# A change to a kernel

A Trainium2 kernel in Tile. Each change is traced through the code before it is run; then its result is given, and at the end why.

## The inputs

From the reference program:

~~~python
D_MODEL = 1024
BATCH = 1
SEQ = 2048
DEPTH = 1
DEC_BATCH = 8
DEC_SEQ = 8
PAST_LEN = 16384
PAGE_SIZE = 128
D_SSM = D_MODEL
SSM_HEAD_DIM = 64
SSM_HEADS = D_SSM // SSM_HEAD_DIM
SSM_GROUPS = 2
SSM_STATE = 128
SSM_CONV = 4
SSM_CHUNK = 128
D_XBC = D_SSM + 2 * SSM_GROUPS * SSM_STATE
D_CONV = D_MODEL // 2
CONV_WIDTH = 31
D_POOL = D_MODEL // 2
POOL_WINDOWS = (2, 4, 8, 16)
POOL_GROUPS = 4
POOL_GROUP_DIM = D_POOL // POOL_GROUPS
POOL_BUF = 15
N_BRANCH = 3
IN_SIZES = (D_SSM, D_XBC, SSM_HEADS, 2 * D_CONV, D_CONV, D_POOL, D_POOL, N_BRANCH * D_MODEL)
D_IN = D_SSM + D_XBC + SSM_HEADS + 3 * D_CONV + 2 * D_POOL + N_BRANCH * D_MODEL
EPS = 1e-6
kernel_name = "hybrid_ssd_conformer_pool_step"
_first_inputs = setup_inputs
_narrow_inputs = setup_inputs
~~~

The reference program's inputs, by name, type and shape:

~~~text
x_prompt: float32 [1, 2048, 1024]
x_sample: float32 [8, 8, 1024]
state_ssm: float32 [1, 8, 16, 64, 128]
state_ssm_conv: float32 [1, 8, 3, 1536]
state_cf_conv: float32 [1, 8, 30, 512]
state_pool: float32 [1, 8, 15, 512]
norm_w: float32 [1, 1024]
w_in: float32 [1, 1024, 8208]
ssm_conv_w: float32 [1, 4, 1536]
ssm_conv_b: float32 [1, 1536]
ssm_dt_bias: float32 [1, 16]
ssm_a_log: float32 [1, 16]
ssm_d: float32 [1, 16]
ssm_norm_w: float32 [1, 1024]
cf_conv_w: float32 [1, 31, 512]
cf_conv_b: float32 [1, 512]
cf_ln_w: float32 [1, 512]
cf_ln_b: float32 [1, 512]
pool_mix_w: float32 [1, 4, 128, 128]
pool_scale: float32 [1, 512]
w_proj_a: float32 [1, 1024, 1024]
w_proj_b: float32 [1, 512, 1024]
w_proj_c: float32 [1, 512, 1024]
w_out: float32 [1, 1024, 1024]
final_norm_w: float32 [1024]
~~~

## The kernel

This version passes the check below. Parts that the changes do not touch are left out, as marked.

~~~python
import numpy as np
import concourse.bacc as bacc
import concourse.bass as bass
import concourse.bass_isa as bass_isa
import concourse.tile as tile
from concourse import mybir
# ... lines 7 to 12 stand in the diff
AX = mybir.AxisListType
PSUM = bass.MemoryType.PSUM
DRAM = bass.MemoryType.DRAM
P = 128
D = 1024
KD = 8
TP = 2048
TS = 64
NB = 8
TL = 8
T = TP + TS
H = 16
EPS = 1e-6
TB = [(0, 512), (512, 512), (1024, 512), (1536, 512), (2048, 64)]
CH = {"z": 0, "xbc": 4, "glu": 10, "gate_b": 14, "u": 16, "gate_c": 18, "ga": 20, "gb": 24, "gc": 28}
C_ID, C_TRI, C_ONE, C_TRIS, C_BLK, C_IND, C_COR, C_N = 0, 128, 256, 384, 448, 512, 520, 584
def trunk(tc, I, O):
    nc = tc.nc
    V, S, G, PE, DMA = nc.vector, nc.scalar, nc.gpsimd, nc.tensor, nc.sync
    MUL, ADD, SUB, MAX = ALU.mult, ALU.add, ALU.subtract, ALU.max
# ... lines 33 to 43 stand in the diff
    cst = cp.tile([P, C_N], F32, name="cst")
    DMA.dma_start(out=cst, in_=I["const"])
    ident, tri, ones = cst[:, C_ID:C_ID + P], cst[:, C_TRI:C_TRI + P], cst[:, C_ONE:C_ONE + P]
    tris, blks = cst[:TS, C_TRIS:C_TRIS + TS], cst[:TS, C_BLK:C_BLK + TS]
    ind = cst[:TS, C_IND:C_IND + NB]
    vec = cp.tile([P, I["vec"].shape[1]], F32, name="vec")
    DMA.dma_start(out=vec, in_=I["vec"])
# ... lines 51 to 56 left out
    cw = vcol(48).rearrange("p (c j) -> p c j", j=4)
    cbias = vcol(12)
# ... lines 59 to 68 left out
    DMA.dma_start(out=mixw, in_=I["mix"])
    def small(name, n=1, dt=F32):
        return smp.tile([P, n], dt, name=name, tag=f"sm{n}_{name}", bufs=4)
    def scale_of(m, extra=1.0, sfx=""):
        g = small("pr" + sfx)
        G.partition_all_reduce(g, m, P, bass_isa.ReduceOp.max)
        c = small("pc" + sfx)
        V.tensor_scalar(c, g, float(extra), 2.0 ** -100, op0=MUL, op1=MAX)
        p2 = small("p2" + sfx)
        V.tensor_scalar(p2.bitcast(I32), c.bitcast(I32), 0x7F800000, None, op0=ALU.bitwise_and)
        inv = small("inv" + sfx)
        V.tensor_scalar(inv, p2, 2.0 ** -14, None, op0=MUL)
        s = small("s" + sfx)
        V.reciprocal(s, inv)
        return s, inv
    def absmax(t, name):
        m = small(name)
        V.tensor_reduce(m, t, axis=AX.XY if len(t.shape) == 3 else AX.X, op=MAX, apply_absolute_value=True)
        return m
    def rstd_of(ss, n, cnt, eng, name):
        r = ss.shape[0]
        def sm(nm, dt=F32):
            return smp.tile([P, n], dt, name=nm, tag=f"rs{n}_{nm}", bufs=2)[:r]
        v, i1, y, a, b = sm("rv"), sm("ri", I32), sm("ry"), sm("ra"), sm("rb")
        V.tensor_scalar(v, ss, 1.0 / cnt, EPS, op0=MUL, op1=ADD)
        V.tensor_scalar(i1, v.bitcast(I32), 1, None, op0=ALU.logical_shift_right)
        V.tensor_scalar(y.bitcast(I32), i1, -1.0, float(0x5F3759DF), op0=MUL, op1=ADD)
        for it in range(3):
            eng.tensor_tensor(a, y, y, op=MUL)
            eng.scalar_tensor_tensor(b, a, -0.5, v, op0=MUL, op1=MUL)
            y2 = sm(f"ry{it}")
            eng.scalar_tensor_tensor(y2, b, 1.5, y, op0=ADD, op1=MUL)
            y = y2
        return y
    def bcast_cols(ps, cols, widths):
        o = 0
        for i, w in enumerate(widths):
            dg = smp.tile([P, P], F32, name="diag", tag="diag", bufs=2)
            V.tensor_scalar(dg[:w, :w], ident[:w, :w], cols[:w, i:i + 1], None, op0=MUL)
            PE.matmul(ps[:, o:o + w], ones[:w, :], dg[:w, :w], start=True, stop=True)
            o += w
    hs, hinv = scale_of(absmax(nw, "nwm"), extra=32.0, sfx="h")
    hs_c, hinv_c = cp.tile([P, 1], F32, name="hsc"), cp.tile([P, 1], F32, name="hinvc")
    V.tensor_copy(hs_c, hs)
    V.tensor_copy(hinv_c, hinv)
    nws = cp.tile([P, KD], F32, name="nws")
    V.tensor_scalar(nws, nw, hs_c, None, op0=MUL)
    ys, yinv = scale_of(absmax(snw, "snm"), extra=22.7, sfx="y")
    yinv_c = cp.tile([P, 1], F32, name="yinvc")
# ... lines 118 to 133 stand in the diff
        V.tensor_tensor(iv, inv, inv_act, op=MUL)
        return w, iv
    def stream(reqs, ahead=1):
        q = []
        it = iter(reqs)
        while True:
            while len(q) <= ahead:
                r = next(it, None)
                if r is None:
                    break
                q.append(load_w(*r))
# ... lines 145 to 205 stand in the diff
    ap_ = pool("xbc", 2)
    stc = sdp.tile([P, 12, 27], F32, name="stc")
    UE = 3 + TP + NB * (TL + 3)
    xbc_chunks = stream([(win[CH["xbc"] + c], KD, hinv_c) for c in range(6)])
    wdt, idt = load_w(I["w_dt"], KD, hinv_c, cols=H)
    for c in range(6):
        w, iv = next(xbc_chunks)
        for cc in range(2):
            cb = 2 * c + cc
            ue = ap_.tile([P, UE], F32, name="ue", tag="ue")
            us = ue[:, 3 + TP:].rearrange("p (b t) -> p b t", t=TL + 3)
            G.memset(ue[:, 0:3], 0.0)
# ... lines 218 to 224 stand in the diff
                    src = [ue[:, j + t0:j + t0 + n] for j in range(4)]
                    dst = ct
                else:
# ... lines 228 to 234 stand in the diff
                S.activation(so[:, :n], ct[:, :n], AF.Silu)
                DMA.dma_start(out=xbc_d[cb, :, t0:t0 + n], in_=so[:, :n])
            G.tensor_copy(stc[:, cb, 0:3], ue[:, TP:TP + 3])
            G.tensor_copy(stc[:, cb, 3:].rearrange("p (b t) -> p b t", t=3), us[:, :, TL:])
    DMA.dma_start(out=O["sconv"], in_=stc)
    NC = TP // P
    pdt = mmp.tile([P, 512], F32, name="pdt", tag="mm")
# ... lines 242 to 248 stand in the diff
            PE.matmul(o, hl, wdt[:, 0, k], start=False, stop=(k == KD - 1))
    ND = (NC + 1) * H
    def dtile(name):
        return sdp.tile([P, ND], F32, name=name)
    def cv(t):
        return t.rearrange("p (c h) -> p c h", h=H)
    dt, dtA, acum, dte = dtile("dt_"), dtile("dtA"), dtile("acum"), dtile("dte")
    etot = sdp.tile([P, NC * H], F32, name="etot")
# ... lines 257 to 264 left out
    S.activation(e, ax, AF.Exp, scale=-1.0)
    V.tensor_scalar(ax, e, 2.0, None, op0=ADD)
    V.reciprocal(t2, ax)
    V.tensor_tensor(tt, e, t2, op=MUL)
    V.tensor_tensor(t2, tt, tt, op=MUL)
# ... lines 270 to 272 left out
    V.scalar_tensor_tensor(q, q, 1.0, tt, op0=ADD, op1=MUL)
    V.tensor_scalar(xr, xr, 0.0, None, op0=MAX)
    V.scalar_tensor_tensor(dt, q, 2.0, xr, op0=MUL, op1=ADD)
# ... lines 276 to 280 left out
    for i in range(2):
        pa = mmt(P)
        PE.matmul(pa, dtA[:, i * P:(i + 1) * P], tri, start=True, stop=True)
        at = tp.tile([P, P], F32, name="at", tag="at", bufs=2)
        S.activation(at, pa, AF.Copy)
        DMA.dma_start(out=acT_d[i * P:(i + 1) * P], in_=at)
    pa = mmt(TS)
    PE.matmul(pa[:H], dtA[:TS, NC * H:ND], tris, start=True, stop=True)
    at = tp.tile([P, P], F32, name="at", tag="at", bufs=2)
    S.activation(at[:H, :TS], pa[:H], AF.Copy)
    DMA.dma_start(out=acTs_d, in_=at[:H, :TS])
# ... lines 292 to 299 stand in the diff
    S.activation(etot, pa[:, :NC * H], AF.Exp)
    V.tensor_tensor(dte[:, :NC * H], pa[:, :NC * H], acum[:, :NC * H], op=SUB)
    V.tensor_tensor(dte[:TS, NC * H:], pa[:TS, NC * H:], acum[:TS, NC * H:], op=SUB)
    S.activation(dte[:, :NC * H], dte[:, :NC * H], AF.Exp)
    S.activation(dte[:TS, NC * H:], dte[:TS, NC * H:], AF.Exp)
    dtm = tp.tile([P, NB, H], F32, name="dtm")
    V.tensor_tensor(dtm[:TS], dtA[:TS, NC * H:ND].unsqueeze(1).to_broadcast([TS, NB, H]),
                    ind.unsqueeze(2).to_broadcast([TS, NB, H]), op=MUL)
    pa = mmt(NB * H)
    PE.matmul(pa, ones[:TS], dtm[:TS].rearrange("p b h -> p (b h)"), start=True, stop=True)
    etos = sdp.tile([P, NB, H], F32, name="etos")
    S.activation(etos, pa.rearrange("p (b h) -> p b h", h=H), AF.Exp)
    tp.release()
    ap_.release()
    y_d = drp.tile([NC + 1, P, KD, P], F32, name="y_d")
    c_d = drp.tile([4, P, T], F32, name="c_d")
# ... lines 316 to 323 stand in the diff
    def ssd_chunk(c):
        L = P if c < NC else TS
        t0 = c * P
        cs = slice(c * H, (c + 1) * H)
        bc = ssp.tile([P, 4, P], F32, name="bc", tag="bc", bufs=2)[:, :, :L]
        DMA.dma_start(out=bc, in_=xbc_d[8:12, :, t0:t0 + L].rearrange("c p t -> p c t"))
        pt = ytile("tr", 2)
        bt = ssp.tile([P, 2, P], F32, name="bt", tag="bt", bufs=2)
# ... lines 332 to 335 left out
        cbm = ssp.tile([P, 2, P], F32, name="cbm", tag="cbm", bufs=2)[:, :, :L]
# ... lines 337 to 342 left out
        for g in range(2):
            R = ssp.tile([P, 8, P], F32, name="R", tag="R", bufs=2)[:, :, :L]
            R2 = ssp.tile([P, 4, P], F32, name="R2", tag="R2", bufs=2)[:, :, :L]
            if c < NC:
# ... lines 347 to 349 left out
            DMA.dma_start(out=R[:L], in_=rows.unsqueeze(0).to_broadcast([L, 8, L]))
            for hh in range(2):
                DMA.dma_start(out=R2[hh * 64:(hh + 1) * 64],
                              in_=rows.rearrange("(b two) l -> two b l", two=2)[hh].unsqueeze(0).to_broadcast([64, 4, L]))
# ... lines 354 to 362 stand in the diff
                PE.transpose(px[:L, b * P:(b + 1) * P], xc[:, b], ident)
            xd = ssp.tile([P, 8, 64], F32, name="xd", tag="xd", bufs=2)
            gs = slice(c * H + 8 * g, c * H + 8 * g + 8)
# ... lines 366 to 372 stand in the diff
                    PE.matmul(py[hh * 64:(hh + 1) * 64, b], xd[:L, 2 * b + hh], R[:L, 2 * b + hh], start=True, stop=True)
            S.activation(R2, R2, AF.Exp)
            y = ssp.tile([P, 4, P], F32, name="y", tag="y", bufs=2)[:, :, :L]
            for b in range(4):
                V.scalar_tensor_tensor(y[:, b], xc[:, b], dsk[:, 4 * g + b:4 * g + b + 1], py[:, b], op0=MUL, op1=ADD)
            sg = state[:, g * 512:(g + 1) * 512]
            if c < NC:
                if c > 0:
                    po = ytile("off")[:, :4 * L].rearrange("p (b l) -> p b l", b=4)
                    for b in range(4):
                        PE.matmul(po[:, b], state[:, (4 * g + b) * P:(4 * g + b + 1) * P], bc[:, 2 + g], start=True, stop=True)
                    V.tensor_tensor(R2, R2, po, op=MUL)
                    V.tensor_tensor(y, y, R2, op=ADD)
                DMA.dma_start(out=y_d[c, :, 4 * g:4 * g + 4], in_=y)
                pst = ytile("st")
# ... lines 388 to 394 stand in the diff
            else:
                yds.append((y, R2, xe))
        if c == NC - 1:
            DMA.dma_start(out=O["ssm_p"], in_=state)
        if c < NC:
# ... lines 400 to 414 stand in the diff
                V.tensor_tensor(sb[:, g * 512:(g + 1) * 512], sb[:, g * 512:(g + 1) * 512], pst, op=ADD)
            DMA.dma_start(out=O["ssm_s"][b], in_=sb)
        for g in range(2):
            y, R2, _ = yds[g]
            V.tensor_tensor(R2, R2, po[:, 4 * g:4 * g + 4], op=MUL)
            V.tensor_tensor(y, y, R2, op=ADD)
            DMA.dma_start(out=y_d[c, :, 4 * g:4 * g + 4, :TS], in_=y)
    def conv31(cb, bi):
        t0, n = TB[bi]
        acc = cvp.tile([P, 512], F32, name="acc", tag="acc", bufs=2)[:, :n]
        if bi < 4:
            vt = cvp.tile([P, 30 + 512], F32, name="vx", tag="vx", bufs=2)
            if bi == 0:
                G.memset(vt[:, :30], 0.0)
                DMA.dma_start(out=vt[:, 30:], in_=v_d[cb, :, :n])
            else:
                DMA.dma_start(out=vt, in_=v_d[cb, :, t0 - 30:t0 + n])
            src = [vt[:, j:j + n] for j in range(31)]
            dst = acc
        else:
            vt = cvp.tile([P, NB, TL + 30], F32, name="vs", tag="vx", bufs=2)
            DMA.dma_start(out=vt[:, :, :30], in_=I["st_cf"][cb])
            DMA.dma_start(out=vt[:, :, 30:], in_=v_d[cb, :, t0:t0 + n].rearrange("p (b t) -> p b t", t=TL))
            DMA.dma_start(out=O["cf_s"][cb], in_=vt[:, :, TL:])
            src = [vt[:, :, j:j + TL] for j in range(31)]
            dst = acc.rearrange("p (b t) -> p b t", t=TL)
        V.tensor_scalar(dst, src[30], fw[:, cb, 30:31], fb[:, cb:cb + 1], op0=MUL, op1=ADD)
        for j in range(30):
            V.scalar_tensor_tensor(dst, src[j], fw[:, cb, j:j + 1], dst, op0=MUL, op1=ADD)
        DMA.dma_start(out=c_d[cb, :, t0:t0 + n], in_=acc)
    PX = 15 + TP + NB * (TL + 15)
    def pool_group(g, wu, iu, wg, ig):
        cc = (g % 2) * P
        wdw = 2 ** (g + 1)
        ue = ucp.tile([P, PX], F32, name="pu", tag="pu", bufs=1)
        us = ue[:, 15 + TP:].rearrange("p (b t) -> p b t", t=TL + 15)
        G.memset(ue[:, :15], 0.0)
# ... lines 452 to 458 stand in the diff
                m = 15 + n
                sa = ucp.tile([P, 15 + 512], F32, name="sa", tag="sa", bufs=2)
                sb = ucp.tile([P, 15 + 512], F32, name="sb2", tag="sb2", bufs=2)
                def sl(x, a, b_):
# ... lines 463 to 465 left out
            else:
# ... lines 467 to 470 left out
                sb = ucp.tile([P, 15 + 512], F32, name="sb2", tag="sb2", bufs=2)[:, :NB * m].rearrange("p (b t) -> p b t", t=m)
# ... lines 472 to 476 left out
            for i in range(g + 1):
# ... lines 478 to 480 left out
                V.tensor_tensor(sl(y, lo, m), sl(x, lo, m), sl(x, lo - d_, m - d_), op=ADD)
                x = y
            if bi == 0:
                V.tensor_tensor(x[:, 15:31], x[:, 15:31], cst[:, C_COR + 16 * g:C_COR + 16 * (g + 1)], op=MUL)
# ... lines 485 to 492 stand in the diff
                PE.matmul(px, mixw[:, g], pm, start=True, stop=True)
            else:
                pmc = ucp.tile([P, TS], F32, name="pmc", tag="pmc", bufs=1)
                G.tensor_copy(pmc.rearrange("p (b t) -> p b t", t=TL), pm)
                PE.matmul(px, mixw[:, g], pmc, start=True, stop=True)
            V.scalar_tensor_tensor(sg, px, psc[:, g:g + 1], sg, op0=MUL, op1=MUL)
            DMA.dma_start(out=yc_d[g, :, t0:t0 + n], in_=sg)
        DMA.dma_start(out=O["pool_p"][g], in_=ue[:, TP:TP + 15])
        DMA.dma_start(out=O["pool_s"][g], in_=us[:, :, TL:])
    c_chunks = stream([(win[CH["u"]], KD, hinv_c), (win[CH["gate_c"]], KD, hinv_c),
                       (win[CH["u"] + 1], KD, hinv_c), (win[CH["gate_c"] + 1], KD, hinv_c)])
    for c in range(NC + 1):
        ssd_chunk(c)
    for half in range(2):
# ... lines 507 to 526 stand in the diff
        V.tensor_copy(iv, inv)
        S.activation(t16[:, 0], f, AF.Copy, scale=s)
# ... lines 529 to 539 stand in the diff
        pmu = lps.tile([P, 512], F32, name="pmu", tag="pmu", bufs=1)[:, :n]
# ... lines 541 to 550 stand in the diff
        for i in range(nt):
            PE.matmul(pv[:w, i:i + 1], sq[:, i * P:i * P + w], ones[:, 0:1], start=True, stop=True)
        rs = rstd_of(pv[:w, :nt], nt, 512, V, "l")
        rB = lps.tile([P, 512], F32, name="rBl", tag="rBl", bufs=1)
        bcast_cols(rB, rs, [w] * nt)
# ... lines 556 to 650 stand in the diff
        reqs += [(win[CH["ga"] + c], KD, hinv_c), (I["w_a"][c], KD, yinv_c)]
    a_chunks = stream(reqs)
    for c in range(4):
        (wg, ig), (wp_, ip) = next(a_chunks), next(a_chunks)
        for cc in range(2):
            j = 2 * c + cc
            for bi, (t0, n) in enumerate(TB):
# ... lines 658 to 727 stand in the diff
}
def host_arrays(i):
    f = {k: np.asarray(v) for k, v in i.items()}
    def chunks(w, c=256):
# ... lines 732 to 739 left out
    cw = f["ssm_conv_w"][0].T.reshape(12, P, 4).transpose(1, 0, 2).reshape(P, 48)
# ... lines 741 to 761 left out
    r = {
# ... lines 763 to 769 left out
        "st_ssm": np.ascontiguousarray(f["state_ssm"][0].transpose(0, 3, 1, 2).reshape(NB, P, D)),
        "st_sconv": cmaj(f["state_ssm_conv"][0]), "st_cf": cmaj(f["state_cf_conv"][0]), "st_pool": cmaj(f["state_pool"][0]),
    }
    return r
def kernel(**inputs):
    nc = bacc.Bacc("TRN2", target_bir_lowering=False, num_devices=1)
# ... lines 776 to 782 stand in the diff
    def heads(s):
        return s.reshape(*s.shape[:-2], P, H, 64).transpose(*range(s.ndim - 2), s.ndim - 1, s.ndim, s.ndim - 2)
    def tail(s):
        return np.ascontiguousarray(s.transpose(*range(2, s.ndim), 0, 1).reshape(*s.shape[2:], -1)[None])
    sc = o["sconv"].transpose(1, 0, 2)
    return (
        o["y"][:TP].reshape(1, TP, D), o["y"][TP:].reshape(NB, TL, D),
# ... lines 790 to 793 left out
~~~

## The check

Each version is built for the chip and then run in the instruction-level simulator with its race detector on. The run must end, and the outputs must be finite and agree with the reference within bounds. A version can fail by a data race, a semaphore race, a deadlock, NaN or inf, wrong values, a read of memory that it has not written, or a refusal by the build. The simulator fills memory that was never written with NaN and refuses most reads of bytes that still belong to an earlier tile. Tile gives a tile its slot at its first write; tiles of one tag take their slots in the order in which the code first writes them, while other ready work may be reordered; a deadlock over slots is found when the kernel is built.

## Change 1, to the kernel above

~~~diff
--- before.py
+++ after.py
@@ -7,6 +7,7 @@
 from concourse.bass_utils import run_bass_kernel_spmd
 F32 = mybir.dt.float32
 F16 = mybir.dt.float16
+BF16 = mybir.dt.bfloat16
 I32 = mybir.dt.int32
 AF = mybir.ActivationFunctionType
 ALU = mybir.AluOpType
@@ -33,11 +34,13 @@
     def pool(name, bufs=1, side="left", space=None, **kw):
         if space is not None:
             kw["space"] = space
+        if space != DRAM:
+            kw.setdefault("reuse_waits", "tile")
         return tc.alloc_tile_pool(name=name, bufs=bufs, side=side, **kw)
     cp = pool("const")
     hp = pool("hT", side="right")
     wsp = pool("wstage", 2)
-    w16p = pool("w16", 3)
+    w16p = pool("w16", 4)
     smp = pool("small", 4)
     drp = pool("dram", 1, space=DRAM)
     mmp = pool("mm", 3, space=PSUM)
@@ -118,16 +121,28 @@
     V.tensor_copy(yinv_c, yinv)
     snws = cp.tile([P, KD], F32, name="snws")
     V.tensor_scalar(snws, snw, ys, None, op0=MUL)
-    def load_w(src, nk, inv_act, cols=256):
-        st = wsp.tile([P, KD, 256], F32, name="wst", tag="wst")
-        st = st[:, :nk, :cols] if cols == 256 else st.rearrange("p k c -> p (k c)")[:, :nk * cols].rearrange(
-            "p (k c) -> p k c", c=cols)
-        DMA.dma_start(out=st, in_=src)
-        s, inv = scale_of(absmax(st, "wm"), sfx="w")
-        w = w16p.tile([P, 2, KD, 256], F16, name="w16", tag="w16") if cols == 256 else cp.tile(
-            [P, 2, KD, cols], F16, name="w16d")
-        S.activation(w[:, 0, :nk], st, AF.Copy, scale=s)
-        V.scalar_tensor_tensor(w[:, 1, :nk], st, s, w[:, 0, :nk], op0=MUL, op1=SUB)
+    def load_w(src, nk, inv_act, cols=256, dst=None):
+        if dst is not None:
+            w = dst
+        elif cols == 256:
+            w = w16p.tile([P, 2, KD, 256], F16, name="w16", tag="w16")
+        else:
+            w = cp.tile([P, 2, KD, cols], F16, name="w16d")
+        step = min(nk, max(4, 1024 // cols))
+        sts, m = [], None
+        for k in range(0, nk, step):
+            st = wsp.tile([P, 1024], F32, name="wst", tag="wst")[:, :step * cols].rearrange("p (k c) -> p k c", c=cols)
+            DMA.dma_start(out=st, in_=src[:, k:k + step])
+            mk = small(f"wm{k}")
+            S.activation(w[:, 0, k:k + step], st, AF.Abs, accum_out=mk)
+            if m is not None:
+                V.tensor_tensor(mk, mk, m, op=ADD)
+            m = mk
+            sts.append((k, st))
+        s, inv = scale_of(m, sfx="w")
+        for k, st in sts:
+            S.activation(w[:, 0, k:k + step], st, AF.Copy, scale=s)
+            V.scalar_tensor_tensor(w[:, 1, k:k + step], st, s, w[:, 0, k:k + step], op0=MUL, op1=SUB)
         if inv_act is None:
             return w, inv
         iv = smp.tile([P, 1], F32, name="winv", tag="winv", bufs=10)
@@ -145,61 +160,75 @@
             if not q:
                 return
             yield q.pop(0)
-    def mm3(ps, w, c0, a, t0, n, nk=KD, cw_=128):
+    def mm3(ps, w, c0, a, n, nk=KD, cw_=128):
         for k in range(nk):
             wh, wl = w[:, 0, k, c0:c0 + cw_], w[:, 1, k, c0:c0 + cw_]
-            ah, al = a[:, 0, k, t0:t0 + n], a[:, 1, k, t0:t0 + n]
+            ah, al = a[:, 0, k, :n], a[:, 1, k, :n]
             PE.matmul(ps, wh, ah, start=(k == 0), stop=False)
             PE.matmul(ps, wh, al, start=False, stop=False)
             PE.matmul(ps, wl, ah, start=False, stop=(k == nk - 1))
     def mmt(n):
         return mmp.tile([P, 512], F32, name="mm", tag="mm")[:, :n]
     win = I["w_in"]
-    hT = hp.tile([P, 2, KD, T], F16, name="hT")
-    glu_chunks = stream([(win[CH["glu"] + c], KD, hinv_c) for c in (0, 2, 1, 3)])
+    cvp = pool("conv", 2, side="right")
+    ucp = pool("poolc", 2, side="right")
+    hT = [hp.tile([P, 2, KD, n], F16, name=f"hT{bi}") for bi, (_, n) in enumerate(TB)]
+    gp = pool("glu", 3)
     xp = pool("x", 2)
     xps = pool("xps", 2, space=PSUM)
-    for bi, (t0, n) in enumerate(TB):
+    def build_h(bi):
+        t0, n = TB[bi]
         nt = max(1, n // P)
         w = min(n, P)
         ss = smp.tile([P, 4], F32, name="ss", tag="ss", bufs=2)
         for i in range(nt):
-            xt = xp.tile([P, D], F32, name="xt", tag="xt", bufs=2)
+            xt = xp.tile([P, D], F32, name="xt", tag="xt", bufs=3)
             DMA.dma_start(out=xt[:w], in_=I["x"][t0 + i * P:t0 + i * P + w])
-            jk = xp.tile([P, D], F32, name="jk", tag="jk", bufs=1)
-            S.activation(jk[:w], xt[:w], AF.Square, accum_out=ss[:w, i:i + 1])
+            S.activation(xt[:w], xt[:w], AF.Square, accum_out=ss[:w, i:i + 1])
+        xks = []
+        for k2 in range(4):
+            xk = xp.tile([P, 2, 512], F32, name="xk", tag="xk", bufs=6)
+            DMA.dma_start(out=xk[:, :, :n], in_=I["xT"][2 * k2:2 * k2 + 2, :, t0:t0 + n].rearrange("k p t -> p k t"))
+            xks.append(xk)
         rs = rstd_of(ss[:w, :nt], nt, D, V, "h")
         rB = xps.tile([P, 512], F32, name="rB", tag="rB")
         bcast_cols(rB, rs, [w] * nt)
-        for k2 in range(4):
-            xk = xp.tile([P, 2, 512], F32, name="xk", tag="xk", bufs=3)
-            DMA.dma_start(out=xk[:, :, :n], in_=I["xT"][2 * k2:2 * k2 + 2, :, t0:t0 + n].rearrange("k p t -> p k t"))
-            for j in range(2):
-                k = 2 * k2 + j
-                V.tensor_tensor(xk[:, j, :n], xk[:, j, :n], rB[:, :n], op=MUL)
-                S.activation(hT[:, 0, k, t0:t0 + n], xk[:, j, :n], AF.Copy, scale=nws[:, k:k + 1])
-                V.scalar_tensor_tensor(hT[:, 1, k, t0:t0 + n], xk[:, j, :n], nws[:, k:k + 1],
-                                       hT[:, 0, k, t0:t0 + n], op0=MUL, op1=SUB)
+        for k in range(KD):
+            xj = xks[k // 2][:, k % 2, :n]
+            V.tensor_tensor(xj, xj, rB[:, :n], op=MUL)
+            S.activation(hT[bi][:, 0, k], xj, AF.Copy, scale=nws[:, k:k + 1])
+            V.scalar_tensor_tensor(hT[bi][:, 1, k], xj, nws[:, k:k + 1], hT[bi][:, 0, k], op0=MUL, op1=SUB)
+    v_d = drp.tile([4, P, T], F32, name="v_d")
+    def glu(half, bi, wv, iv, wg, ig):
+        t0, n = TB[bi]
+        for cc in range(2):
+            cb = 2 * half + cc
+            pg = mmt(n)
+            mm3(pg, wg, cc * P, hT[bi], n)
+            sg = gp.tile([P, 512], F32, name="sg", tag="sg")[:, :n]
+            S.activation(sg, pg, AF.Sigmoid, scale=ig)
+            pv = mmt(n)
+            mm3(pv, wv, cc * P, hT[bi], n)
+            vt = gp.tile([P, 512], F32, name="vt", tag="vt")[:, :n]
+            V.scalar_tensor_tensor(vt, pv, iv, sg, op0=MUL, op1=MUL)
+            DMA.dma_start(out=v_d[cb, :, t0:t0 + n], in_=vt)
+            if bi == 3:
+                DMA.dma_start(out=O["cf_p"][cb], in_=vt[:, 512 - 30:])
+    g0, g1 = CH["glu"], CH["glu"] + 2
+    build_h(0)
+    wv, iv = load_w(win[g0], KD, hinv_c)
+    wg, ig = load_w(win[g1], KD, hinv_c)
+    for bi in range(5):
+        if bi < 4:
+            build_h(bi + 1)
+        glu(0, bi, wv, iv, wg, ig)
+        if bi == 1:
+            wv2, iv2 = load_w(win[g0 + 1], KD, hinv_c)
+    wg2, ig2 = load_w(win[g1 + 1], KD, hinv_c)
     xps.release()
     xp.release()
-    v_d = drp.tile([4, P, T], F32, name="v_d")
-    gp = pool("glu", 3)
-    for half in range(2):
-        (wv, iv), (wg, ig) = next(glu_chunks), next(glu_chunks)
-        for bi, (t0, n) in enumerate(TB):
-            for cc in range(2):
-                cb = 2 * half + cc
-                pg = mmt(n)
-                mm3(pg, wg, cc * P, hT, t0, n)
-                sg = gp.tile([P, 512], F32, name="sg", tag="sg")[:, :n]
-                S.activation(sg, pg, AF.Sigmoid, scale=ig)
-                pv = mmt(n)
-                mm3(pv, wv, cc * P, hT, t0, n)
-                vt = gp.tile([P, 512], F32, name="vt", tag="vt")[:, :n]
-                V.scalar_tensor_tensor(vt, pv, iv, sg, op0=MUL, op1=MUL)
-                DMA.dma_start(out=v_d[cb, :, t0:t0 + n], in_=vt)
-                if bi == 3:
-                    DMA.dma_start(out=O["cf_p"][cb], in_=vt[:, 512 - 30:])
+    for bi in range(5):
+        glu(1, bi, wv2, iv2, wg2, ig2)
     gp.release()
     xbc_d = drp.tile([12, P, T], F32, name="xbc_d")
     sdp = pool("dt", 1)
@@ -218,7 +247,7 @@
             DMA.dma_start(out=us[:, :, 0:3], in_=I["st_sconv"][cb])
             for bi, (t0, n) in enumerate(TB):
                 ps = mmt(n)
-                mm3(ps, w, cc * P, hT, t0, n)
+                mm3(ps, w, cc * P, hT[bi], n)
                 ct = ap_.tile([P, 512], F32, name="ct", tag="ct", bufs=3)
                 if bi < 4:
                     S.activation(ue[:, 3 + t0:3 + t0 + n], ps, AF.Copy, scale=iv)
@@ -228,7 +257,7 @@
                     S.activation(us[:, :, 3:], ps.rearrange("p (b t) -> p b t", t=TL), AF.Copy, scale=iv)
                     src = [us[:, :, j:j + TL] for j in range(4)]
                     dst = ct[:, :n].rearrange("p (b t) -> p b t", t=TL)
-                V.tensor_scalar(dst, src[3], cw[:, cb, 3:4], cbias[:, cb:cb + 1], op0=MUL, op1=ADD)
+                S.activation(dst, src[3], AF.Identity, scale=cw[:, cb, 3:4], bias=cbias[:, cb:cb + 1])
                 for j in (2, 1, 0):
                     V.scalar_tensor_tensor(dst, src[j], cw[:, cb, j:j + 1], dst, op0=MUL, op1=ADD)
                 so = ap_.tile([P, 512], F32, name="so", tag="so", bufs=3)
@@ -242,7 +271,8 @@
     for c in range(NC + 1):
         m = P if c < NC else TS
         for k in range(KD):
-            hh, hl = hT[:, 0, k, c * P:c * P + m], hT[:, 1, k, c * P:c * P + m]
+            hb, o0 = hT[c // 4], (c % 4) * P
+            hh, hl = hb[:, 0, k, o0:o0 + m], hb[:, 1, k, o0:o0 + m]
             o = pdt[:m, c * H:(c + 1) * H]
             PE.matmul(o, hh, wdt[:, 0, k], start=(k == 0), stop=False)
             PE.matmul(o, hh, wdt[:, 1, k], start=False, stop=False)
@@ -292,8 +322,8 @@
     pa = mmt(ND)
     PE.matmul(pa[:, :NC * H], tri, dtA[:, :NC * H], start=True, stop=True)
     PE.matmul(pa[:TS, NC * H:], tris, dtA[:TS, NC * H:ND], start=True, stop=True)
-    V.tensor_copy(acum[:, :NC * H], pa[:, :NC * H])
-    V.tensor_copy(acum[:TS, NC * H:], pa[:TS, NC * H:])
+    S.activation(acum[:, :NC * H], pa[:, :NC * H], AF.Copy)
+    S.activation(acum[:TS, NC * H:], pa[:TS, NC * H:], AF.Copy)
     pa = mmt(ND)
     PE.matmul(pa[:, :NC * H], ones, dtA[:, :NC * H], start=True, stop=True)
     PE.matmul(pa[:TS, NC * H:], blks, dtA[:TS, NC * H:ND], start=True, stop=True)
@@ -316,8 +346,6 @@
     yc_d = drp.tile([4, P, T], F32, name="yc_d")
     ssp = pool("ssd", 2)
     yps = pool("yps", 1, space=PSUM)
-    cvp = pool("conv", 2)
-    ucp = pool("poolc", 2)
     def ytile(tag, bufs=1):
         return yps.tile([P, 512], F32, name=tag, tag=tag, bufs=bufs)
     state = sdp.tile([P, D], F32, name="state")
@@ -354,9 +382,9 @@
             xc = ssp.tile([P, 4, P], F32, name="xc", tag="xc", bufs=2)[:, :, :L]
             DMA.dma_start(out=xc, in_=xbc_d[4 * g:4 * g + 4, :, t0:t0 + L].rearrange("c p t -> p c t"))
             for h in range(8):
-                V.tensor_scalar(R[:L, h], R[:L, h], acum[:L, c * H + 8 * g + h:c * H + 8 * g + h + 1], 0.0,
-                                op0=SUB, op1=ALU.min)
-            S.activation(R[:L], R[:L], AF.Exp)
+                col = c * H + 8 * g + h
+                S.activation(R[:L, h], R[:L, h], AF.Relu, scale=-1.0, bias=acum[:L, col:col + 1])
+            S.activation(R[:L], R[:L], AF.Exp, scale=-1.0)
             V.tensor_tensor(R[:L], R[:L], cbm[:L, g].unsqueeze(1).to_broadcast([L, 8, L]), op=MUL)
             px = ytile("tr", 2)
             for b in range(4):
@@ -366,7 +394,7 @@
             V.tensor_tensor(xd[:L], px[:L].rearrange("p (h d) -> p h d", d=64),
                             dt[:L, gs].unsqueeze(2).to_broadcast([L, 8, 64]), op=MUL)
             xe = ssp.tile([P, 8, 64], F32, name="xe", tag="xe", bufs=2)
-            G.tensor_tensor(xe[:L], xd[:L], dte[:L, gs].unsqueeze(2).to_broadcast([L, 8, 64]), op=MUL)
+            V.tensor_tensor(xe[:L], xd[:L], dte[:L, gs].unsqueeze(2).to_broadcast([L, 8, 64]), op=MUL)
             py = ytile("y")[:, :4 * L].rearrange("p (b l) -> p b l", b=4)
             for b in range(4):
                 for hh in range(2):
@@ -388,7 +416,7 @@
                 PE.matmul(pst, bt[:L, g], xe[:L].rearrange("p h d -> p (h d)"), start=True, stop=True)
                 if c > 0:
                     s3 = sg.rearrange("p (h d) -> p h d", d=64)
-                    G.tensor_tensor(s3, s3, etot[:, gs].unsqueeze(2).to_broadcast([P, 8, 64]), op=MUL)
+                    V.tensor_tensor(s3, s3, etot[:, gs].unsqueeze(2).to_broadcast([P, 8, 64]), op=MUL)
                     V.tensor_tensor(sg, sg, pst, op=ADD)
                 else:
                     V.tensor_copy(sg, pst)
@@ -400,15 +428,15 @@
             return
         po = ytile("off").rearrange("p (b l) -> p b l", l=TS)
         for b in range(NB):
-            sb = ssp.tile([P, D], F32, name="sb", tag="sb", bufs=2)
+            sb = ssp.tile([P, D], F32, name="sb", tag="R", bufs=2)
             DMA.dma_start(out=sb, in_=I["st_ssm"][b])
             for blk in range(KD):
                 PE.matmul(po[:, blk, b * TL:(b + 1) * TL], sb[:, blk * P:(blk + 1) * P],
                           bc[:, 2 + blk // 4, b * TL:(b + 1) * TL], start=True, stop=True)
-            bm = ssp.tile([P, 2, P], F32, name="bm", tag="bm", bufs=2)
+            bm = ssp.tile([P, 2, P], F32, name="bm", tag="cbm", bufs=2)
             V.tensor_scalar(bm[:TS], bt[:TS], ind[:, b:b + 1], None, op0=MUL)
             s3 = sb.rearrange("p (h d) -> p h d", d=64)
-            G.tensor_tensor(s3, s3, etos[:, b].unsqueeze(2).to_broadcast([P, H, 64]), op=MUL)
+            V.tensor_tensor(s3, s3, etos[:, b].unsqueeze(2).to_broadcast([P, H, 64]), op=MUL)
             for g in range(2):
                 pst = ytile("st")
                 PE.matmul(pst, bm[:TS, g], yds[g][2][:TS].rearrange("p h d -> p (h d)"), start=True, stop=True)
@@ -452,7 +480,7 @@
         DMA.dma_start(out=us[:, :, :15], in_=I["st_pool"][g])
         for bi, (t0, n) in enumerate(TB):
             ps = mmt(n)
-            mm3(ps, wu, cc, hT, t0, n)
+            mm3(ps, wu, cc, hT[bi], n)
             if bi < 4:
                 S.activation(ue[:, 15 + t0:15 + t0 + n], ps, AF.Copy, scale=iu)
                 s = ue[:, t0:t0 + 15 + n]
@@ -485,8 +513,8 @@
             pm = sl(x, 15, m)
             V.scalar_tensor_tensor(pm, pm, 1.0 / wdw, cur_u, op0=MUL, op1=SUB)
             pg = mmt(n)
-            mm3(pg, wg, cc, hT, t0, n)
-            sg = ucp.tile([P, 512], F32, name="sgc", tag="sgc", bufs=2)[:, :n]
+            mm3(pg, wg, cc, hT[bi], n)
+            sg = ucp.tile([P, 512], F32, name="sgc", tag="sgc", bufs=3)[:, :n]
             S.activation(sg, pg, AF.Silu, scale=ig)
             px = mmt(n)
             if bi < 4:
@@ -507,20 +535,34 @@
         (wu, iu), (wg, ig) = next(c_chunks), next(c_chunks)
         for g in (2 * half, 2 * half + 1):
             pool_group(g, wu, iu, wg, ig)
+    gb_d = drp.tile([4, P, T], F32, name="gb_d")
+    gb_chunks = stream([(win[CH["gate_b"] + c], KD, hinv_c) for c in range(2)])
+    for c in range(2):
+        wg, ig = next(gb_chunks)
+        for cc in range(2):
+            for bi, (t0, n) in enumerate(TB):
+                pg = mmt(n)
+                mm3(pg, wg, cc * P, hT[bi], n)
+                sg = ucp.tile([P, 512], F32, name="sgb", tag="sgc", bufs=3)[:, :n]
+                S.activation(sg, pg, AF.Silu, scale=ig)
+                DMA.dma_start(out=gb_d[2 * c + cc, :, t0:t0 + n], in_=sg)
     for bi in range(5):
         for cb in range(4):
             conv31(cb, bi)
-    ucp.release()
-    cvp.release()
     yps.release()
     ssp.release()
     sdp.release()
-    y16p = pool("y16", 1)
-    lp = pool("ln", 2)
-    lps = pool("lps", 2, space=PSUM)
-    gbw = list(stream([(win[CH["gate_b"]], KD, hinv_c), (win[CH["gate_b"] + 1], KD, hinv_c)], ahead=2))
+    ucp.release()
+    cvp.release()
+    ycp = pool("yc16", 1)
+    mp = pool("merge", 1)
+    ybp = pool("yb16", 1)
+    lp = pool("ln", 1)
+    lps = pool("lps", 1, space=PSUM)
     yb16, yc16 = [], []
-    def split(f, n, name, bi):
+    def t512(name, n):
+        return lp.tile([P, 512], F32, name=name, tag="t512", bufs=3)[:, :n]
+    def split(y16p, f, n, name, bi):
         s, inv = scale_of(absmax(f, name + "m"), sfx="a")
         t16 = y16p.tile([P, 2, 4, n], F16, name=f"{name}{bi}")
         iv = y16p.tile([P, 1], F32, name=f"{name}i{bi}")
@@ -529,11 +571,15 @@
         V.scalar_tensor_tensor(t16[:, 1], f, s, t16[:, 0], op0=MUL, op1=SUB)
         return t16, iv
     for bi, (t0, n) in enumerate(TB):
+        yt = lp.tile([P, 4, 512], F32, name="lc2", tag="lc")[:, :, :n]
+        DMA.dma_start(out=yt, in_=yc_d[:, :, t0:t0 + n].rearrange("c p t -> p c t"))
+        yc16.append(split(ycp, yt, n, "yc", bi))
+    for bi, (t0, n) in enumerate(TB):
         w = min(n, P)
         nt = max(1, n // P)
         ct = lp.tile([P, 4, 512], F32, name="lc", tag="lc")[:, :, :n]
         DMA.dma_start(out=ct, in_=c_d[:, :, t0:t0 + n].rearrange("c p t -> p c t"))
-        s01 = lp.tile([P, 512], F32, name="s01", tag="l1", bufs=3)[:, :n]
+        s01 = t512("s01", n)
         V.tensor_tensor(s01, ct[:, 0], ct[:, 1], op=ADD)
         V.tensor_tensor(s01, s01, ct[:, 2], op=ADD)
         V.tensor_tensor(s01, s01, ct[:, 3], op=ADD)
@@ -541,10 +587,10 @@
         PE.matmul(pmu, ones, s01, start=True, stop=True)
         for cb in range(4):
             V.scalar_tensor_tensor(ct[:, cb], pmu, -1.0 / 512, ct[:, cb], op0=MUL, op1=ADD)
-        sq = lp.tile([P, 512], F32, name="lsq", tag="l1", bufs=3)[:, :n]
+        sq = t512("lsq", n)
         S.activation(sq, ct[:, 0], AF.Square)
         for cb in range(1, 4):
-            s1 = lp.tile([P, 512], F32, name="ls1", tag="l1", bufs=3)[:, :n]
+            s1 = t512("ls1", n)
             S.activation(s1, ct[:, cb], AF.Square)
             V.tensor_tensor(sq, sq, s1, op=ADD)
         pv = lps.tile([P, 4], F32, name="pvar", tag="pvar", bufs=1)
@@ -556,95 +602,99 @@
         for cb in range(4):
             V.tensor_tensor(ct[:, cb], ct[:, cb], rB[:, :n], op=MUL)
             S.activation(ct[:, cb], ct[:, cb], AF.Silu, scale=lnw[:, cb:cb + 1], bias=lnb[:, cb:cb + 1])
-        for cb in range(4):
-            wg, ig = gbw[cb // 2]
-            pg = mmt(n)
-            mm3(pg, wg, (cb % 2) * P, hT, t0, n)
-            sg = lp.tile([P, 512], F32, name="sgb", tag="l1", bufs=3)[:, :n]
-            S.activation(sg, pg, AF.Silu, scale=ig)
+            sg = t512("sgb", n)
+            DMA.dma_start(out=sg, in_=gb_d[cb, :, t0:t0 + n])
             V.tensor_tensor(ct[:, cb], ct[:, cb], sg, op=MUL)
-        yb16.append(split(ct, n, "yb", bi))
-        yt = lp.tile([P, 4, 512], F32, name="lc2", tag="lc")[:, :, :n]
-        DMA.dma_start(out=yt, in_=yc_d[:, :, t0:t0 + n].rearrange("c p t -> p c t"))
-        yc16.append(split(yt, n, "yc", bi))
-    lps.release()
-    lp.release()
+        yb16.append(split(ybp, ct, n, "yb", bi))
     m_d = drp.tile([KD, P, T], F32, name="m_d")
-    mp = pool("merge", 2)
     reqs = []
     for c in range(4):
-        reqs += [(win[CH["gb"] + c], KD, hinv_c), (I["w_b"][c], 4, None),
-                 (win[CH["gc"] + c], KD, hinv_c), (I["w_c"][c], 4, None)]
+        reqs += [(win[CH["gc"] + c], KD, hinv_c), (I["w_c"][c], 4, None)]
+    for c in range(4):
+        reqs += [(win[CH["gb"] + c], KD, hinv_c), (I["w_b"][c], 4, None)]
     bc_chunks = stream(reqs)
-    for c in range(4):
-        for br, y16 in ((0, yb16), (1, yc16)):
+    for br, y16 in ((0, yc16), (1, yb16)):
+        for c in range(4):
             (wg, ig), (wp_, ip) = next(bc_chunks), next(bc_chunks)
             for cc in range(2):
                 j = 2 * c + cc
                 for bi, (t0, n) in enumerate(TB):
                     pg = mmt(n)
-                    mm3(pg, wg, cc * P, hT, t0, n)
-                    sg = mp.tile([P, 512], F32, name="msg", tag="msg")[:, :n]
+                    mm3(pg, wg, cc * P, hT[bi], n)
+                    sg = mp.tile([P, 512], F32, name="msg", tag="msg", bufs=2)[:, :n]
                     S.activation(sg, pg, AF.Sigmoid, scale=ig)
                     t16, tiv = y16[bi]
                     iv = small("mi")
                     V.tensor_tensor(iv, ip, tiv, op=MUL)
                     po = mmt(n)
-                    mm3(po, wp_, cc * P, t16, 0, n, nk=4)
-                    mt = mp.tile([P, 512], F32, name="mt", tag="mt", bufs=3)[:, :n]
-                    V.scalar_tensor_tensor(mt, po, iv, sg, op0=MUL, op1=MUL)
-                    if br == 0:
-                        DMA.dma_start(out=m_d[j, :, t0:t0 + n], in_=mt)
-                    else:
-                        ml = mp.tile([P, 512], F32, name="ml", tag="ml")[:, :n]
+                    mm3(po, wp_, cc * P, t16, n, nk=4)
+                    V.scalar_tensor_tensor(sg, po, iv, sg, op0=MUL, op1=MUL)
+                    if br == 1:
+                        ml = mp.tile([P, 512], F32, name="ml", tag="ml", bufs=2)[:, :n]
                         DMA.dma_start(out=ml, in_=m_d[j, :, t0:t0 + n])
-                        V.tensor_tensor(mt, mt, ml, op=ADD)
-                        DMA.dma_start(out=m_d[j, :, t0:t0 + n], in_=mt)
+                        V.tensor_tensor(sg, sg, ml, op=ADD)
+                    DMA.dma_start(out=m_d[j, :, t0:t0 + n], in_=sg)
+    lps.release()
+    lp.release()
+    ybp.release()
     mp.release()
-    y16p.release()
+    ycp.release()
     yap = pool("ya", 1)
-    ya = yap.tile([P, 2, KD, T], F16, name="ya")
+    ya = [yap.tile([P, 2, KD, n], F16, name=f"ya{bi}") for bi, (_, n) in enumerate(TB)]
     zp = pool("z", 1)
     zps = pool("zps", 2, space=PSUM)
+    def z_in(g, bi, zw):
+        t0, n = TB[bi]
+        w = min(n, P)
+        nt = max(1, n // P)
+        yg = zp.tile([P, 4, 512], F32, name="yg", tag="yg", bufs=2)[:, :, :n]
+        for cc in range(4):
+            for i in range(nt):
+                DMA.dma_start(out=yg[:, cc, i * P:i * P + w], in_=y_d[t0 // P + i, :, 4 * g + cc, :w])
+        sacc = zp.tile([P, 512], F32, name="sacc", tag="sacc", bufs=1)[:, :n]
+        for cc in range(4):
+            wz, iz = zw[cc // 2]
+            pz = mmt(n)
+            mm3(pz, wz, (cc % 2) * P, hT[bi], n)
+            sz = zp.tile([P, 512], F32, name="sz", tag="sz", bufs=2)[:, :n]
+            S.activation(sz, pz, AF.Silu, scale=iz)
+            V.tensor_tensor(yg[:, cc], yg[:, cc], sz, op=MUL)
+            if cc == 0:
+                S.activation(sacc, yg[:, cc], AF.Square)
+            else:
+                S.activation(sz, yg[:, cc], AF.Square)
+                V.tensor_tensor(sacc, sacc, sz, op=ADD)
+        return g, bi, yg, sacc
+    def z_out(g, bi, yg, sacc):
+        n = TB[bi][1]
+        w = min(n, P)
+        nt = max(1, n // P)
+        pv = zps.tile([P, 4], F32, name="pvz", tag="pvz", bufs=1)
+        for i in range(nt):
+            PE.matmul(pv[:w, i:i + 1], sacc[:, i * P:i * P + w], ones[:, 0:1], start=True, stop=True)
+        rs = rstd_of(pv[:w, :nt], nt, 512, V, "z")
+        rB = zps.tile([P, 512], F32, name="rBz", tag="rBz", bufs=2)
+        bcast_cols(rB, rs, [w] * nt)
+        for cc in range(4):
+            k = 4 * g + cc
+            V.tensor_tensor(yg[:, cc], yg[:, cc], rB[:, :n], op=MUL)
+            S.activation(ya[bi][:, 0, k], yg[:, cc], AF.Copy, scale=snws[:, k:k + 1])
+            V.scalar_tensor_tensor(ya[bi][:, 1, k], yg[:, cc], snws[:, k:k + 1], ya[bi][:, 0, k], op0=MUL, op1=SUB)
     z_chunks = stream([(win[CH["z"] + c], KD, hinv_c) for c in range(4)])
+    pend = None
     for g in range(2):
         zw = [next(z_chunks), next(z_chunks)]
-        for bi, (t0, n) in enumerate(TB):
-            w = min(n, P)
-            nt = max(1, n // P)
-            yg = zp.tile([P, 4, 512], F32, name="yg", tag="yg", bufs=2)[:, :, :n]
-            for cc in range(4):
-                for i in range(nt):
-                    DMA.dma_start(out=yg[:, cc, i * P:i * P + w], in_=y_d[t0 // P + i, :, 4 * g + cc, :w])
-            sacc = zp.tile([P, 512], F32, name="sacc", tag="sacc", bufs=1)[:, :n]
-            for cc in range(4):
-                wz, iz = zw[cc // 2]
-                pz = mmt(n)
-                mm3(pz, wz, (cc % 2) * P, hT, t0, n)
-                sz = zp.tile([P, 512], F32, name="sz", tag="sz", bufs=2)[:, :n]
-                S.activation(sz, pz, AF.Silu, scale=iz)
-                V.tensor_tensor(yg[:, cc], yg[:, cc], sz, op=MUL)
-                if cc == 0:
-                    S.activation(sacc, yg[:, cc], AF.Square)
-                else:
-                    S.activation(sz, yg[:, cc], AF.Square)
-                    V.tensor_tensor(sacc, sacc, sz, op=ADD)
-            pv = zps.tile([P, 4], F32, name="pvz", tag="pvz", bufs=1)
-            for i in range(nt):
-                PE.matmul(pv[:w, i:i + 1], sacc[:, i * P:i * P + w], ones[:, 0:1], start=True, stop=True)
-            rs = rstd_of(pv[:w, :nt], nt, 512, V, "z")
-            rB = zps.tile([P, 512], F32, name="rBz", tag="rBz", bufs=2)
-            bcast_cols(rB, rs, [w] * nt)
-            for cc in range(4):
-                k = 4 * g + cc
-                V.tensor_tensor(yg[:, cc], yg[:, cc], rB[:, :n], op=MUL)
-                S.activation(ya[:, 0, k, t0:t0 + n], yg[:, cc], AF.Copy, scale=snws[:, k:k + 1])
-                V.scalar_tensor_tensor(ya[:, 1, k, t0:t0 + n], yg[:, cc], snws[:, k:k + 1], ya[:, 0, k, t0:t0 + n],
-                                       op0=MUL, op1=SUB)
+        for bi in range(5):
+            cur = z_in(g, bi, zw)
+            if pend is not None:
+                z_out(*pend)
+            pend = cur
+    z_out(*pend)
     zps.release()
     zp.release()
     mg_d = drp.tile([KD, P, T], F32, name="mg_d")
     dp = pool("merge2", 2)
+    wop = pool("wo", 1, side="right")
     mgm = cp.tile([P, 5, KD], F32, name="mgm")
     reqs = []
     for c in range(4):
@@ -658,70 +708,70 @@
                 ml = dp.tile([P, 512], F32, name="ml2", tag="ml2", bufs=3)[:, :n]
                 DMA.dma_start(out=ml, in_=m_d[j, :, t0:t0 + n])
                 pg = mmt(n)
-                mm3(pg, wg, cc * P, hT, t0, n)
+                mm3(pg, wg, cc * P, hT[bi], n)
                 sg = dp.tile([P, 512], F32, name="sg2", tag="sg2")[:, :n]
                 S.activation(sg, pg, AF.Sigmoid, scale=ig)
                 po = mmt(n)
-                mm3(po, wp_, cc * P, ya, t0, n)
+                mm3(po, wp_, cc * P, ya[bi], n)
                 V.scalar_tensor_tensor(sg, po, ip, sg, op0=MUL, op1=MUL)
                 V.tensor_tensor(ml, ml, sg, op=ADD)
                 V.tensor_reduce(mgm[:, bi, j:j + 1], ml, axis=AX.X, op=MAX, apply_absolute_value=True)
                 DMA.dma_start(out=mg_d[j, :, t0:t0 + n], in_=ml)
+    wo = []
+    for c in range(4):
+        dst = wop.tile([P, 2, KD, 256], F16, name="wo0") if c == 0 else None
+        wo.append(load_w(I["w_out"][c], KD, None, dst=dst))
     dp.release()
     yap.release()
-    hp.release()
     op = pool("out", 2)
     ops = pool("ops", 2, space=PSUM)
+    m16s = [op.tile([P, 2, KD, 512], F16, name=f"m16_{i}", bufs=1) for i in range(2)]
     fnw = op.tile([P, D], F32, name="fnw", bufs=1)
     DMA.dma_start(out=fnw, in_=I["fnw"])
-    wo = [(lambda w_, i_: (w_, i_))(*load_w_out(tc, nc, op, wsp, scale_of, absmax, I["w_out"][c], c)) for c in range(4)]
     for bi, (t0, n) in enumerate(TB):
         w = min(n, P)
         nt = max(1, n // P)
-        mf = op.tile([P, KD, 512], F32, name="mf", tag="mf", bufs=1)[:, :, :n]
-        DMA.dma_start(out=mf, in_=mg_d[:, :, t0:t0 + n].rearrange("c p t -> p c t"))
         s, inv = scale_of(absmax(mgm[:, bi], "mgx"), sfx="m")
-        m16 = op.tile([P, 2, KD, 512], F16, name="m16", tag="m16")[:, :, :, :n]
-        for k in range(KD):
-            S.activation(m16[:, 0, k], mf[:, k], AF.Copy, scale=s)
-            V.scalar_tensor_tensor(m16[:, 1, k], mf[:, k], s, m16[:, 0, k], op0=MUL, op1=SUB)
+        m16 = m16s[bi % 2][:, :, :, :n]
+        for k in range(0, KD, 2):
+            mf = op.tile([P, 2, 512], F32, name="mf", tag="mf", bufs=3)[:, :, :n]
+            DMA.dma_start(out=mf, in_=mg_d[k:k + 2, :, t0:t0 + n].rearrange("c p t -> p c t"))
+            S.activation(m16[:, 0, k:k + 2], mf, AF.Copy, scale=s)
+            V.scalar_tensor_tensor(m16[:, 1, k:k + 2], mf, s, m16[:, 0, k:k + 2], op0=MUL, op1=SUB)
         ivs = []
         for c in range(4):
             iv = smp.tile([P, 1], F32, name="oiv", tag="oiv", bufs=10)
             V.tensor_tensor(iv, inv, wo[c][1], op=MUL)
             ivs.append(iv)
+        xts = []
         for i in range(nt):
             r0 = t0 + i * P
-            xt = op.tile([P, D], F32, name="xo", tag="xo", bufs=3)
+            xt = op.tile([P, D], F32, name="xo", tag="xo", bufs=6)
             DMA.dma_start(out=xt[:w], in_=I["x"][r0:r0 + w])
-            for c in range(4):
-                ps = ops.tile([P, 512], F32, name="po", tag="po", bufs=3)[:w, :256]
-                wt = wo[c][0]
+            xts.append(xt)
+        for c in range(4):
+            wt = wo[c][0]
+            for i in range(nt):
+                ps = ops.tile([P, 512], F32, name="po", tag="po", bufs=4)[:w, :256]
                 for k in range(KD):
                     mh, ml_ = m16[:, 0, k, i * P:i * P + w], m16[:, 1, k, i * P:i * P + w]
                     PE.matmul(ps, mh, wt[:, 0, k], start=(k == 0), stop=False)
                     PE.matmul(ps, mh, wt[:, 1, k], start=False, stop=False)
                     PE.matmul(ps, ml_, wt[:, 0, k], start=False, stop=(k == KD - 1))
-                xs = xt[:w, c * 256:(c + 1) * 256]
+                xs = xts[i][:w, c * 256:(c + 1) * 256]
                 V.scalar_tensor_tensor(xs, ps, ivs[c][:w], xs, op0=MUL, op1=ADD)
+        for i in range(nt):
+            r0 = t0 + i * P
+            xt = xts[i]
             ss = smp.tile([P, 1], F32, name="sso", tag="sso", bufs=2)
-            jk = op.tile([P, D], F32, name="jo", tag="jo", bufs=2)
+            jk = op.tile([P, D], BF16, name="jo", tag="jo", bufs=1)
             S.activation(jk[:w], xt[:w], AF.Square, accum_out=ss[:w])
             rs = rstd_of(ss[:w], 1, D, V, "o")
             V.scalar_tensor_tensor(xt[:w], xt[:w], rs, fnw[:w], op0=MUL, op1=MUL)
             DMA.dma_start(out=O["y"][r0:r0 + w], in_=xt[:w])
-    for p_ in (ops, op, mmp, drp, smp, w16p, wsp, cp):
+    for p_ in (ops, op, wop, hp, mmp, drp, smp, w16p, wsp, cp):
         p_.release()
-def load_w_out(tc, nc, op, wsp, scale_of, absmax, src, c):
-    st = wsp.tile([P, KD, 256], F32, name="wsto", tag="wst")
-    nc.sync.dma_start(out=st, in_=src)
-    s, inv = scale_of(absmax(st, "wom"), sfx="w")
-    w = op.tile([P, 2, KD, 256], F16, name=f"wo{c}", bufs=1)
-    iv = op.tile([P, 1], F32, name=f"woi{c}", bufs=1)
-    nc.vector.tensor_copy(iv, inv)
-    nc.scalar.activation(w[:, 0], st, AF.Copy, scale=s)
-    nc.vector.scalar_tensor_tensor(w[:, 1], st, s, w[:, 0], op0=ALU.mult, op1=ALU.subtract)
-    return w, iv
+TCKW = dict(schedule_with_timeline_sim=True)
 OUTS = {
     "y": (T, D), "ssm_p": (P, D), "ssm_s": (NB, P, D), "sconv": (P, 12, 27),
     "cf_p": (4, P, 30), "cf_s": (4, P, NB, 30), "pool_p": (4, P, 15), "pool_s": (4, P, NB, 15),
@@ -776,7 +826,7 @@
     arrays = host_arrays(inputs)
     I = {k: nc.dram_tensor(f"in_{k}", v.shape, F32, kind="ExternalInput").ap() for k, v in arrays.items()}
     O = {k: nc.dram_tensor(f"out_{k}", s, F32, kind="ExternalOutput").ap() for k, s in OUTS.items()}
-    with tile.TileContext(nc) as tc:
+    with tile.TileContext(nc, **TCKW) as tc:
         trunk(tc, I, O)
     r = run_bass_kernel_spmd(nc, [{f"in_{k}": v for k, v in arrays.items()}], core_ids=[0])
     o = {k: np.asarray(r.results[0][f"out_{k}"]) for k in OUTS}
~~~

### Trace

1. Hunks in order.
 - BF16 is added as a name.
 - `pool` gets `reuse_waits="tile"` for all but DRAM pools. w16 goes from 3 to 4 slots.
 - `load_w` is rewritten: wst pieces of 1024 fp32, Abs with `accum_out`, optional `dst`.
 - `mm3` loses t0. hT becomes five tiles. cvp/ucp move to the right side. `build_h` and `glu` are interleaved.
 - The xbc tap and the acum copies move to ScalarE. pdt indexing changes.
 - The decay becomes Relu then Exp with scale -1. Some G multiplies become V. sb shares tag R, bm shares cbm.
 - gate_b is computed early into gb_d. sgc has 3 slots.
 - ycp/mp/ybp/lp are reordered, and the merge runs branch by branch.
 - ya becomes five tiles. z is split into `z_in`/`z_out`.
 - w_out goes through `load_w`. The output stage has m16s, mf by pairs, xo 6, jo BF16. TCKW is added.

2. `load_w` shapes. For cols=256, nk=8: step = min(8, max(4,4)) = 4, pieces k=0 and 4, each 4*256 = 1024 elements, exactly the tile. For nk=4 there is one piece. For cols=16: step = min(8,64) = 8, 128 elements, one piece. Two pieces take both wst slots and are held at least until `s` exists, which depends on no other piece (the Abs that feeds it also needs the w16 slot, step 4). The next load's first piece waits for the residual of piece 0, and nothing earlier needs that next load. No cycle.

3. Does the sum in place of the maximum break the fp16 split? `m` is the per-partition sum of |w|. `scale_of` takes the largest over partitions, so sum*s < 2^15 and no element overflows. With 2048 elements a typical scaled weight is about 16. Its high part errs by about 2^-8, and the low part is a normal fp16. Only elements below about 0.1 have subnormal residues near 3e-5, about 2e-6 of a typical weight even if dropped. `inv` comes from the same `p2`, so undoing the scale is exact. Abs output in w[:,0] is overwritten by the Copy that follows. The accumulator adds fp32 results, as the Trainium skill's activation-tables page states, so F16 output does not degrade it.

4. w16 slots. wv, wg, wv2, wg2 occupy four. The xbc stream is a generator, so its first load comes at `next`, after both glu halves are written down. In paired streams, the third `next` creates load 4 and the fourth creates load 5, whose slot belongs to load 1, last used in the previous pair. At the end, wo0 sits in wop and wo1..3 take three slots, with no later load. Their inv tiles are tag `sm1_invw`, bufs=4: exactly four live, and the later `scale_of` uses sfx "m". They survive.

5. `build_h`: xk holds 4 of 6 slots per block. xt has 3, each freed after the in-place Square. bi=4: n=64, w=64, nt=1. `hT[bi]` is full width n and is written for every k before glu(bi) reads it. pdt: c=0 gives hT[0] offset 0; c=7 gives hT[1] offset 384; c=16 gives hT[4], offset 0, m=64. In bounds.

6. Decay: old value min(R-acum,0). New value relu(acum-R), then exp of its negative: identical. The bias `acum[:L,col]` is [L,1] fp32 SBUF, written by the ScalarE copies for 128 rows, or 64 rows at c=16, where L=64. The Identity tap computes src*cw+cbias as before. V replacements read SBUF tiles starting at partition 0, so the two-quadrant hazard does not arise.

7. Tag sharing in chunk 16. R tiles are last read by the py matmuls. yds keeps only y, R2 and xe, so sb may take R's two slots (4096 B each, equal size). cbm is last read in the R multiply, before bm. In order.

8. z pipeline: is `sacc` with bufs=1 a deadlock? `z_in(g,bi+1)` is written before `z_out(pend)`, whose `PE.matmul(pv..., sacc...)` reads the old sacc. The new sacc's first write, the Square at cc=0, must wait for that matmul. The matmul needs old sacc, ones and pvz. pvz has one slot, freed by the preceding `z_out`'s rstd. None of these needs the new block. Old z_in instructions need sz and mm slots only from work before them. The new z_in may stall with sz and pz tiles held, but `z_out` takes neither; it uses pvz, rBz, diag and rs tags. Since other ready work may be moved ahead of the blocked write, the graph has no cycle. yg: two slots; block bi+2 waits for `z_out(bi)`, already written down. This closes too, though it depends on reordering.

9. Releases. Left: xp then gp; tp, ap_; ssp, sdp; lp, ybp, mp, ycp; zp; dp, yap; op, smp, w16p, wsp, cp. Right: ucp, cvp above hp, later wop then hp. All last-in first-out. PSUM banks: mm 3 + xps 2; +yps 5 = 8; +lps 3; +zps 3; +ops 4. At most 8.

10. Space, tightest stage (merge/ln), in bytes: hT 32*2112 = 67584. yc and yb 33792+160 each = 67904. w16 32768. wst 8192. mp 8192. lp 8192+6144 = 14336. Sum 198976. About 212,800 is usable, leaving about 13,800 for cp and smp. cp: cst 2336, mix about 2048, w16d 512, small tiles 320, vec perhaps 1024 = 6240. smp: 33 small tags*128 = 4224, ea 256, winv/oiv 640, diag 1024, rs 1024, ss/sso 128 = 7296. Total 212512, under by roughly 300. Some of cp stands in omitted lines, so this cannot be settled exactly. The z stage gives 67584*2+40960+22528 = 198656, slightly less. The glu stage is near 204000 and the ssd stage similar. Nothing printed exceeds the limit.

11. ln/merge order. t512: s01, sq, then three s1 rotate through the other two slots, sq held. lc bufs=1 serialises only. gb_d is fully written for all four cb before reads. m_d is written for every j,bi in br=0 before br=1 reads it, and DRAM pool tiles are tracked. In-place sg is an elementwise update.

12. Output stage: m16s alternate 0,1,0,1,0, rewritten by tracked writes. mf pairs k,k+1 match the mg_d slices. xts holds at most 4 of 6. po has 4 slots, each freed by its V add. jo in BF16 is discarded, while ss is fp32. With hp kept open: 40960+67584+8192+75776 = 192512, which is smaller.

13. Weighing. No wrong index, unwritten read or slot cycle was found. Remaining risks: the space margin of step 10, the unfamiliar options `reuse_waits` and `schedule_with_timeline_sim`, and the single sacc slot. The riskiest new access is the new sacc Square over the pending sacc, closed by the `z_out` matmul needing nothing from the new block. The forecast is a pass, with a build refusal or a deadlock as the alternatives.

Verdict before the run: it passes the check (chance of passing: 73 in 100).

### Result

The version passed the check.

## Why change 1 passed

A near version produced NaN or inf:

~~~text
NonfiniteError: dt.float32@R_5220_set+256:[[1024, 128], [1, 128]]_acted has 453 nonfinite elements, 2.764892578125%
~~~

From that version to this one (the hunks that bear on the fault; 14 others are left out):

~~~diff
--- before.py
+++ after.py
@@ -321,12 +323,12 @@
     PE.matmul(pa[:, :NC * H], tri, dtA[:, :NC * H], start=True, stop=True)
     PE.matmul(pa[:TS, NC * H:], tris, dtA[:TS, NC * H:ND], start=True, stop=True)
-    S.activation(acum[:, :NC * H], pa[:, :NC * H], AF.Copy, scale=-1.0)
-    S.activation(acum[:TS, NC * H:], pa[:TS, NC * H:], AF.Copy, scale=-1.0)
+    S.activation(acum[:, :NC * H], pa[:, :NC * H], AF.Copy)
+    S.activation(acum[:TS, NC * H:], pa[:TS, NC * H:], AF.Copy)
     pa = mmt(ND)
     PE.matmul(pa[:, :NC * H], ones, dtA[:, :NC * H], start=True, stop=True)
     PE.matmul(pa[:TS, NC * H:], blks, dtA[:TS, NC * H:ND], start=True, stop=True)
     S.activation(etot, pa[:, :NC * H], AF.Exp)
-    V.tensor_tensor(dte[:, :NC * H], pa[:, :NC * H], acum[:, :NC * H], op=ADD)
-    V.tensor_tensor(dte[:TS, NC * H:], pa[:TS, NC * H:], acum[:TS, NC * H:], op=ADD)
+    V.tensor_tensor(dte[:, :NC * H], pa[:, :NC * H], acum[:, :NC * H], op=SUB)
+    V.tensor_tensor(dte[:TS, NC * H:], pa[:TS, NC * H:], acum[:TS, NC * H:], op=SUB)
     S.activation(dte[:, :NC * H], dte[:, :NC * H], AF.Exp)
     S.activation(dte[:TS, NC * H:], dte[:TS, NC * H:], AF.Exp)
@@ -384,6 +384,7 @@
             for h in range(8):
                 col = c * H + 8 * g + h
-                S.activation(R[:L, h], R[:L, h], AF.Exp, bias=acum[:L, col:col + 1])
-            V.scalar_tensor_tensor(R[:L], R[:L], 1.0, cbm[:L, g].unsqueeze(1).to_broadcast([L, 8, L]), op0=ALU.min, op1=MUL)
+                S.activation(R[:L, h], R[:L, h], AF.Relu, scale=-1.0, bias=acum[:L, col:col + 1])
+            S.activation(R[:L], R[:L], AF.Exp, scale=-1.0)
+            V.tensor_tensor(R[:L], R[:L], cbm[:L, g].unsqueeze(1).to_broadcast([L, 8, L]), op=MUL)
             px = ytile("tr", 2)
             for b in range(4):
~~~

The easiest place to break is the decay `exp(R-acum)`. For positions on the wrong side of the diagonal the difference is positive, and over 128 steps it can pass the fp32 exponent's range, about 88.7.

This version computes `AF.Relu, scale=-1.0, bias=acum[...]`, which is max(acum-R, 0). It then runs `AF.Exp, scale=-1.0`, so the exponent is at most 0 and the result at most 1. The kernel before had the same bound through `op0=SUB, op1=ALU.min` with 0.0.

The near version stored the negated sum in `acum`, ran `AF.Exp` unclamped and applied `op0=ALU.min` with 1.0 only afterwards. Its message fits that activation: the row step 1024 is 8*128, offset 256 is head slice 2, and 453 of 128*128 = 16384 elements is 2.7649 %.

The message gives no values. It is overflow to inf all the same: a NaN or +inf in the bias would fail a whole row of 128 and one in `R`, which is broadcast over the partitions, a whole column, and no set of whole rows and columns has 453 elements. The deciding rule comes from the message: an activation's result may not be nonfinite, even if the next instruction would clamp it. On a chip the later min would probably have turned inf into 1 (not run).

The trace in hindsight. Step 6 decided it: "New value relu(acum-R), then exp of its negative: identical" to the old min form. It never says that the order of clamp and Exp keeps the result finite, so the risk was closed only by equivalence.

Step 3 is false in "Only elements below about 0.1 have subnormal residues": any element near an fp16 grid point can have one, harmlessly. Its "about 16" is the upper end; the heaviest partition's mean lies from 8 to 16.

The byte sums recount: 198976, 212512 and a margin of about 300. Step 10's total partly rests on omitted lines. Step 8 leans on reordering. The result settles both doubts, and those over `reuse_waits` and `schedule_with_timeline_sim`, for the build and simulator only.

To carry over. When a change rewrites a masked exponential, check that the argument is clamped before `AF.Exp`. A min applied after it leaves an inf in between, which this check refuses.
